# A change to a kernel

A Trainium2 kernel in Tile for eight cores. Each change is traced through the code before it is run; then its result is given, and at the end why.

## The inputs

From the reference program:

~~~python
D_MODEL = 1024
BATCH = 1
SEQ = 256
DEPTH = 2
CHUNK = 64
Q_BLOCK = 128
HEAD_DIM = 64
FOX_HEADS = 8
FOX_DIM = FOX_HEADS * HEAD_DIM
GLA_HEADS = 4
GLA_DK = 64
GLA_DV = 128
GLA_QK = GLA_HEADS * GLA_DK
GLA_V = GLA_HEADS * GLA_DV
GLA_RANK = 16
GLA_TAU = 16.0
MIX_WIDTH = FOX_DIM + GLA_V
IN_COLS = 3 * FOX_DIM + FOX_HEADS + 2 * GLA_QK + 2 * GLA_V + GLA_RANK
S5_GROUP = 16
S5_GROUPS = D_MODEL // S5_GROUP
S5_STATE = 64
D_FF = 2816
N_EXPERTS = 8
TOP_K = 2
EXPERT_FF = 2816
N_EVEN = (DEPTH + 1) // 2
N_ODD = DEPTH // 2
EPS = 1e-6
kernel_name = "fox_gla_s5_moe_adaln_hybrid"
~~~

The reference program's inputs, by name, type and shape, before any split over the cores:

~~~text
x: bfloat16 [1, 256, 1024]
c: bfloat16 [1, 1024]
e_norm_mix: bfloat16 [1, 1024]
e_mod_mix_w: bfloat16 [1, 1024, 3072]
e_mod_mix_b: bfloat16 [1, 3072]
e_w_in: bfloat16 [1, 1024, 3096]
e_fox_fb: bfloat16 [1, 8]
e_gla_w2: bfloat16 [1, 16, 256]
e_gla_b2: bfloat16 [1, 256]
e_gla_norm: bfloat16 [1, 128]
e_w_o: bfloat16 [1, 1024, 1024]
e_norm_ffn: bfloat16 [1, 1024]
e_mod_ffn_w: bfloat16 [1, 1024, 3072]
e_mod_ffn_b: bfloat16 [1, 3072]
e_ffn_gate: bfloat16 [1, 1024, 2816]
e_ffn_up: bfloat16 [1, 1024, 2816]
e_ffn_down: bfloat16 [1, 2816, 1024]
o_norm_mix: bfloat16 [1, 1024]
o_mod_mix_w: bfloat16 [1, 1024, 3072]
o_mod_mix_b: bfloat16 [1, 3072]
o_w_in: bfloat16 [1, 1024, 1024]
o_lam_re: bfloat16 [1, 64, 64]
o_lam_im: bfloat16 [1, 64, 64]
o_log_dt: bfloat16 [1, 64]
o_b_re: bfloat16 [1, 64, 64, 16]
o_b_im: bfloat16 [1, 64, 64, 16]
o_c_re: bfloat16 [1, 64, 16, 64]
o_c_im: bfloat16 [1, 64, 16, 64]
o_d_skip: bfloat16 [1, 1024]
o_w_glu: bfloat16 [1, 1024, 1024]
o_w_o: bfloat16 [1, 1024, 1024]
o_norm_ffn: bfloat16 [1, 1024]
o_mod_ffn_w: bfloat16 [1, 1024, 3072]
o_mod_ffn_b: bfloat16 [1, 3072]
o_router: bfloat16 [1, 1024, 8]
o_exp_gate: bfloat16 [1, 8, 1024, 2816]
o_exp_up: bfloat16 [1, 8, 1024, 2816]
o_exp_down: bfloat16 [1, 8, 2816, 1024]
final_norm: bfloat16 [1024]
~~~

## The kernel

This version passes the check below. Parts that the changes do not touch are left out, as marked.

~~~python
import math
import numpy as np
import concourse.bass as bass
from concourse import mybir
ALL = ("core_a", "core_b", "hbm")
GROUPS = [list(range(8))]
EPS = 1e-6
L = 8
NCH = 32
def input_shard_spec():
    col = (None, ALL)
    return {
        "e_norm_mix": col, "e_norm_ffn": col, "o_norm_mix": col, "o_norm_ffn": col,
        "o_d_skip": col, "final_norm": (ALL,),
        "e_w_o": (None, None, ALL), "o_w_in": (None, None, ALL),
        "o_w_glu": (None, None, ALL), "o_w_o": (None, None, ALL),
        "e_ffn_gate": (None, None, ALL), "e_ffn_up": (None, None, ALL),
        "e_ffn_down": (None, ALL, None),
        "e_fox_fb": col,
        "o_lam_re": (None, ALL, None), "o_lam_im": (None, ALL, None), "o_log_dt": col,
        "o_b_re": (None, ALL, None, None), "o_b_im": (None, ALL, None, None),
        "o_c_re": (None, ALL, None, None), "o_c_im": (None, ALL, None, None),
# ... lines 23 to 26 left out
def kernel(tc, ins, outs):
# ... lines 28 to 30 left out
    A = mybir.ActivationFunctionType
    O = mybir.AluOpType
    X = mybir.AxisListType
    V, S, G, T, SP = nc.vector, nc.scalar, nc.gpsimd, nc.tensor, nc.sync
    uid = [0]
    def nm(p="t"):
        uid[0] += 1
        return f"{p}{uid[0]}"
    pid = SP.partition_id()
    import contextlib
    with contextlib.ExitStack() as stack:
# ... lines 42 to 48 left out
        def open_pool(name, side="left", bufs=1):
            st = contextlib.ExitStack()
            pools[name] = (st, st.enter_context(tc.sbuf_pool(name=name, bufs=bufs, side=side, reuse_waits="tile")))
            return pools[name][1]
        def close_pool(name):
            pools[name][0].close()
        phase = [None]
        def C(shape, d=f32, n="c"):
            x = nm(n)
            return cp.tile(shape, d, name=x, tag=x)
        def W(shape, d=f32, tag=None):
            x = nm("w")
            return phase[0].tile(shape, d, name=x, tag=tag or x)
        def PS(tag, d=f32, cols=512):
            return psp.tile([128, cols], d, name=nm("ps"), tag=tag)
        def mm(out, lhsT, rhs, start, stop):
            return T.matmul(out, lhsT=lhsT, rhs=rhs, start=start, stop=stop, skip_group_check=True)
        def table(name):
            S.preload_act_table_set(name)
        act = S.activation
        def raw(t):
            return t[:].bitcast(dt.uint16) if t.dtype == f16 else t[:]
        def broadcast(pairs):
            with tc.collective(replica_groups=GROUPS, shared_outs=[d[:] for d, _ in pairs], sems=len(pairs)) as cc:
                ns = [cc.remote_dma_broadcast_einops(raw(d), raw(s_), remote_sem=cc.sems[i],
                                                     repeat="R p f -> S p R f")
                      for i, (d, s_) in enumerate(pairs)]
                for i, (d, _) in enumerate(pairs):
                    cc.wait_inc(cc.sems[i], ns[i], acquire=[d[:]])
        WL = 264
        def exchange(mh, ml):
            hh = rxp.tile([128, 8, mh.shape[1]], f16, name=nm("hh"), tag="rxh")
            hl = rxp.tile([128, 8, ml.shape[1]], f16, name=nm("hl"), tag="rxl")
            broadcast([(hh, mh), (hl, ml)])
            return hh, hl
        def alltoall(src, dst):
            with tc.collective(replica_groups=GROUPS, shared_outs=[dst[:]], sems=1) as cc:
                n = cc.remote_dma_broadcast_einops(dst[:], src[:], remote_sem=cc.sems[0],
                                                   rearrange="R P S F -> S P R F")
                cc.wait_inc(cc.sems[0], n, acquire=[dst[:]])
# ... lines 89 to 92 left out
        def P(pool, shape, d=f32):
            x = nm("p")
            return pool.tile(shape, d, name=x, tag=x)
        def Q5(shape, d=f32, tag=None):
            x = nm("q")
            return (pools["ffn"][1] if "ffn" in pools else ffnw).tile(shape, d, name=x, tag=tag or x)
        def S5(shape, d=f32, tag=None):
            x = nm("s")
            return s5p.tile(shape, d, name=x, tag=tag or x)
        table("natural_log_exp_and_others")
        win = ins["e_w_in"][0]
        def load_mod_w(name):
            w = mwp.tile([128, 8, 3, 128], bf16, name=nm("mw"), tag="mw")
            b = C([128, 3], bf16)
            h = (w, b, name)
            for s in range(2):
                load_mod_slice(h, s)
            SP.dma_start(out=b[:], in_=ins[name + "_b"][0].rearrange("(s n) -> n s", s=3)[bass.ds(pid * 128, 128), :])
            return h
        def load_mod_slice(h, s):
            w, _, name = h
            SP.dma_start(out=w[:, :, s, :], in_=ins[name + "_w"][0, :, bass.ds(pid * 128 + s * 1024, 128)]
                         .rearrange("(k p) n -> p k n", p=128))
        def vec(name):
            v = C([128, 1], bf16)
            ap = ins[name][:] if name == "final_norm" else ins[name][0]
            SP.dma_start(out=v[:], in_=ap.unsqueeze(1))
            return v
        def load_win(dst, off, n):
            SP.dma_start(out=dst, in_=win[:, bass.ds(off, n)].rearrange("(k p) n -> p k n", p=128))
        def load_sq(dst, name):
            SP.dma_start(out=dst[:], in_=ins[name][0].rearrange("(k p) n -> p k n", p=128))
        def hold(dst, after):
            V.tensor_copy(out=dst, in_=after)
        ccol = C([128, 8], bf16)
        SP.dma_start(out=ccol[:], in_=ins["c"][0].rearrange("(k p) -> p k", p=128))
        xs = C([128, 2, 128], bf16)
        xfull = W([128, 2, 1024], bf16)
        SP.dma_start(out=xfull[:], in_=ins["x"][0].rearrange("(i p) d -> p i d", p=128))
        SP.dma_start(out=xs[:], in_=ins["x"][0, :, bass.ds(pid * 128, 128)].rearrange("(i p) d -> p i d", p=128))
        mw_mix = load_mod_w("e_mod_mix")
        nw_mix = vec("e_norm_mix")
# ... lines 135 to 139 left out
        V.memset(wC[:], 0.0)
        SP.dma_start(out=wC[:, :, 0:16], in_=win[:, 3080:3096].rearrange("(k p) n -> p k n", p=128))
        load_win(wC[:, :, 32:33], pid + 1536, 1)
        load_win(wC[:, :, 64:128], pid * 64 + 2568, 64)
        load_win(wA[:, :, 0:64], pid * 64, 64)
        load_win(wA[:, :, 64:128], hp * 64 + 1544, 64)
        w2 = C([16, 64], bf16)
        SP.dma_start(out=w2[:], in_=ins["e_gla_w2"][0, :, bass.ds(hp * 64, 64)])
        b2 = C([128, 1], bf16)
        SP.dma_start(out=b2[64:128, :], in_=ins["e_gla_b2"][0, bass.ds(hp * 64, 64)].unsqueeze(1))
        fb = C([128, 1], bf16)
        SP.dma_start(out=fb[32:33, :], in_=ins["e_fox_fb"][:, :])
        ones = C([128, 128])
        V.memset(ones[:], 1.0)
        epsc = C([128, 1])
        V.memset(epsc[:], EPS)
        nhalf = C([128, 2])
        V.memset(nhalf[:], -0.5)
# ... lines 158 to 160 left out
        BA = Q5([128, 2, L, 4, 32], f16)
        CA = S5([128, 2, 4, L + 1, 32], f16)
        BB = Q5([128, 2, 4, 32], f16)
        KT = S5([128, L, 128], f16)
# ... lines 165 to 174 left out
        V.tensor_copy(out=c32[:], in_=ccol[:])
        ce = W([128, 8])
        V.tensor_scalar(out=ce[:], in0=c32[:], scalar1=-80.0, scalar2=None, op0=O.max)
        act(out=ce[:], in_=ce[:], func=A.Exp, scale=-1.0)
        V.tensor_scalar_add(ce[:], ce[:], 1.0)
        V.reciprocal(ce[:], ce[:])
# ... lines 181 to 183 left out
        V.tensor_copy(out=sc16[:, :, 0], in_=sc32[:])
        V.tensor_tensor(out=sc16[:, :, 1], in0=sc32[:], in1=sc16[:, :, 0], op=O.subtract)
        def mods_mm(h):
            w, b, _ = h
            p = PS("m")
            for s in range(2):
                for k in range(8):
                    mm(p[:, 2 * s:2 * s + 2], w[:, k, s, :], sc16[:, k, :], k == 0, k == 7)
            return p
        def mods_fin(h, p, normw):
            _, b, _ = h
            b1 = C([128, 1])
            V.tensor_scalar(out=b1[:], in0=b[:, 1:2], scalar1=1.0, scalar2=None, op0=O.add)
            t = C([128, 2])
            V.tensor_reduce(out=t[:], in_=p[:, 0:4].rearrange("p (s h) -> p s h", h=2), axis=X.X, op=O.add)
            a = C([128, 1])
            V.scalar_tensor_tensor(out=a[:], in0=t[:, 1:2], scalar=b1[:], in1=normw[:], op0=O.add, op1=O.mult)
            m = C([128, 1])
            V.tensor_tensor(out=m[:], in0=t[:, 0:1], in1=b[:, 0:1], op=O.add)
            return m, a
        def gate_mm(h):
            w, b, _ = h
            p = PS("m")
            for k in range(8):
                mm(p[:, 0:2], w[:, k, 2, :], sc16[:, k, :], k == 0, k == 7)
            return p
        def gate_fin(h, p):
            m = C([128, 1])
            V.tensor_reduce(out=m[:], in_=p[:, 0:2], axis=X.X, op=O.add)
            V.tensor_tensor(out=m[:], in0=m[:], in1=h[1][:, 2:3], op=O.add)
            return m
        def hilo2(mh, ml, src, scale=None):
            if scale is None:
                S.copy(out=mh[:], in_=src)
                V.tensor_tensor(out=ml[:, 0:256], in0=src, in1=mh[:], op=O.subtract)
            else:
                act(out=mh[:], in_=src, func=A.Copy, scale=scale)
                V.scalar_tensor_tensor(out=ml[:, 0:256], in0=src, scalar=scale, in1=mh[:], op0=O.mult,
                                       op1=O.subtract)
        def rstd_of(out, ss, n):
            act(out=out, in_=ss, func=A.Ln, scale=1.0 / n, bias=epsc[64:128, :])
            act(out=out, in_=out, func=A.Exp, scale=-0.5)
        def rstd_small(out, ss, n):
            V.tensor_scalar(out=out, in0=ss, scalar1=1.0 / n, scalar2=EPS, op0=O.mult, op1=O.add)
            G.tensor_tensor(out=out, in0=out, in1=nhalf[:], op=O.pow)
        wz = C([128, 512], bf16)
        V.memset(wz[:], 0.0)
        def warm(n, tag="m"):
            p = PS(tag) if n else None
            for _ in range(n):
                mm(p[:], wz[:, 0:128], wz[:], True, True)
        sq = W([128, 1024], bf16)
        ssx = W([128, 2])
        sq2 = W([128, 1024], bf16)
        act(out=sq[:], in_=xfull[:, 0, :], func=A.Square, accum_out=ssx[:, 0:1])
        V.scalar_tensor_tensor(out=sq2[:], in0=xfull[:, 1, :], scalar=1.0, in1=xfull[:, 1, :],
                               op0=O.mult, op1=O.mult, accum_out=ssx[:, 1:2])
        rx0 = W([128, 2])
        rstd_small(rx0[:], ssx[:], 1024.0)
        identb = C([128, 128], bf16)
        V.tensor_copy(out=identb[:], in_=ident[:])
        xn = W([128, 2, 128])
        for i in range(2):
            V.tensor_scalar(out=xn[:, i, :], in0=xs[:, i, :], scalar1=rx0[:, i:i + 1], scalar2=None, op0=O.mult)
        pt = PS("g")
        for i in range(2):
            T.transpose(pt[:, i * 128:(i + 1) * 128], xn[:, i, :], ident[:])
        ptx = PS("u", bf16, 1024)
        for i in range(2):
            T.transpose(ptx[:, i * 128:(i + 1) * 128], xs[:, i, :], identb[:])
        m_mix, a_mix = mods_fin(mw_mix, mods_mm(mw_mix), nw_mix)
        mh1, ml1 = W([128, 256], f16), W([128, 256], f16)
        act(out=mh1[:], in_=pt[:, 0:256], func=A.Identity, scale=a_mix[:], bias=m_mix[:])
        h32 = W([128, 256])
        V.tensor_scalar(out=h32[:], in0=pt[:, 0:256], scalar1=a_mix[:], scalar2=m_mix[:], op0=O.mult, op1=O.add)
        V.tensor_tensor(out=ml1[:], in0=h32[:], in1=mh1[:], op=O.subtract)
        warm(8)
        h1 = exchange(mh1, ml1)
        mneg = C([128, 128], bf16)
        G.affine_select(out=mneg[:], in_=zeros[:], pattern=[[-1, 128]], compare_op=O.is_ge, fill=-1e30,
                        base=0, channel_multiplier=1)
        G.affine_select(out=mc[:], in_=mc[:], pattern=[[1, 256]], compare_op=O.is_ge, fill=0.0,
                        base=0, channel_multiplier=-1)
        iota = C([128, 128])
        G.iota(iota[:], pattern=[[1, 128]], base=0, channel_multiplier=0,
               allow_small_or_imprecise_dtypes=True)
        trib = C([128, 128], bf16)
        G.affine_select(out=trib[:], in_=ones[:], pattern=[[1, 128]], compare_op=O.is_gt, fill=0.0,
                        base=0, channel_multiplier=-1)
        hold(wB[0:1, 0, 64:65], ml1[0:1, 0:1])
        lreb, limb, ldtb = C([128, 4], bf16), C([128, 4], bf16), C([128, 4], bf16)
        def load_two(dst, src):
            for two in range(2):
                SP.dma_start(out=dst[two * 64:two * 64 + 64], in_=src[two])
        load_win(wB[:, :, 64:128], hp * 64 + 1800, 64)
        load_win(wB[:, :, 0:64], pid * 64 + 512, 64)
        load_two(ldtb, [ins["o_log_dt"][0].rearrange("(gp two) -> two gp", two=2)[i].partition_broadcast(64)
                        for i in range(2)])
        load_win(wV[:, :, 64:128], pid * 64 + 2056 + 64 - (pid % 2) * 128, 64)
        load_two(lreb, ins["o_lam_re"][0].rearrange("(gp two) s -> two s gp", two=2))
        load_win(wV[:, :, 128:192], pid * 64 + 2056, 64)
        load_two(limb, ins["o_lam_im"][0].rearrange("(gp two) s -> two s gp", two=2))
        load_win(wV[:, :, 0:64], pid * 64 + 1024, 64)
        gn = C([128, 1], bf16)
        SP.dma_start(out=gn[64:128, :], in_=ins["e_gla_norm"][0, bass.ds((pid % 2) * 64, 64)].unsqueeze(1))
        mw_ffn = load_mod_w("e_mod_ffn")
        nw_ffn = vec("e_norm_ffn")
        br, bi = C([128, 4, 16], bf16), C([128, 4, 16], bf16)
        cnat = C([128, 2, 64], bf16)
        wo = C([128, 8, 128], bf16)
        SP.dma_start(out=wo[0:64, :, :], in_=ins["e_w_o"][0, 0:512, :].rearrange("(k p) n -> p k n", p=64))
        load_two(br, ins["o_b_re"][0].rearrange("(gp two) s k -> two s gp k", two=2))
        SP.dma_start(out=wo[64:128, :, :], in_=ins["e_w_o"][0, 512:1024, :].rearrange("(k p) n -> p k n", p=64))
        load_two(bi, ins["o_b_im"][0].rearrange("(gp two) s k -> two s gp k", two=2))
        load_mod_slice(mw_mix, 2)
        SP.dma_start(out=cnat[:, 0, :], in_=ins["o_c_re"][0].rearrange("g k s -> (g k) s"))
        SP.dma_start(out=cnat[:, 1, :], in_=ins["o_c_im"][0].rearrange("g k s -> (g k) s"))
        mw_s5 = load_mod_w("o_mod_mix")
        nw_s5 = vec("o_norm_mix")
        wg = P(ffnw, [128, 8, 384], bf16)
        wu = P(ffnw, [128, 8, 384], bf16)
        V.memset(wg[:, :, 352:384], 0.0)
        V.memset(wu[:, :, 352:384], 0.0)
        xT = C([128, 256])
        V.tensor_copy(out=xT[:], in_=ptx[:, 0:256])
        identh = C([128, 128], f16)
        V.tensor_copy(out=identh[:], in_=ident[:])
# ... lines 311 to 316 left out
        BAT = S5([128, 2 * L, 128], f16)
        def shift_cols(ml, m):
            V.tensor_copy(out=ml[:, 256:257], in_=m[:, 0:1])
            V.tensor_tensor(out=ml[:, 257:258], in0=m[:, 0:1], in1=ml[:, 256:257], op=O.subtract)
        def proj(p, wt, rows, h, n=256):
            for i in range(2):
                for k in range(8):
                    mm(p[0:rows, 0:n], wt[:, k, 0:rows], h[i][:, k, 0:n], i == 0 and k == 0, i == 1 and k == 7)
        pA, pB, pC = PS("g"), PS("u"), PS("y")
        proj(pC, wC, 128, h1)
        glr = W([16, 2, 256], f16)
        S.copy(out=glr[:, 0, :], in_=pC[0:16, 0:256])
        V.tensor_tensor(out=glr[:, 1, :], in0=pC[0:16, 0:256], in1=glr[:, 0, :], op=O.subtract)
        pL = PS("m")
        for i in range(2):
            for k in range(8):
                mm(pA[:, 0:256], wA[:, k, :], h1[i][:, k, 0:256], i == 0 and k == 0, i == 1 and k == 7)
            if i == 0:
                for h in range(2):
# ... lines 336 to 340 left out
        V.tensor_scalar(out=gc[g6, :], in0=pC[g6, 0:256], scalar1=-80.0, scalar2=None, op0=O.max)
        act(out=lat[g6, :], in_=pL[g6, 0:256], func=A.Abs, bias=b2[g6, :])
        act(out=lat[g6, :], in_=lat[g6, :], func=A.Exp, scale=-1.0)
        V.tensor_scalar(out=la[g6, :], in0=pL[g6, 0:256], scalar1=b2[g6, :], scalar2=0.0, op0=O.add, op1=O.min)
        act(out=lat[g6, :], in_=lat[g6, :], func=A.Ln, bias=1.0)
        cum = W([128, 256])
        bcum = W([128, 256])
        V.tensor_tensor(out=la[g6, :], in0=la[g6, :], in1=lat[g6, :], op=O.subtract)
        act(out=lt[f1, :], in_=pC[f1, 0:256], func=A.Abs, bias=fb[f1, :])
        V.tensor_tensor_scan(out=bcum[g6, :], data0=onesr[g6, :], data1=la[g6, :], initial=0.0,
                             op0=O.mult, op1=O.add)
        act(out=lt[f1, :], in_=lt[f1, :], func=A.Exp, scale=-1.0)
        act(out=lt[f1, :], in_=lt[f1, :], func=A.Ln, bias=1.0)
        NK = 4 * (L + 1)
        NB = 4 * NCH
# ... lines 356 to 363 left out
        G.tensor_add(den[:], den[:], dn2[:])
        act(out=dts[:], in_=ldtb[:], func=A.Exp)
        TWO_PI_HI, TWO_PI_LO, MAGIC = 6.28125, 2 * math.pi - 6.28125, 12582912.0
        def reduce_angle(t, n):
            qf_ = Q5([128, n])
            G.tensor_scalar(out=qf_[:], in0=t, scalar1=1.0 / (2 * math.pi), scalar2=MAGIC, op0=O.mult, op1=O.add)
            G.tensor_scalar(out=qf_[:], in0=qf_[:], scalar1=-MAGIC, scalar2=None, op0=O.add)
            qh = Q5([128, n])
            for c in (-TWO_PI_HI, -TWO_PI_LO):
                G.tensor_scalar(out=qh[:], in0=qf_[:], scalar1=c, scalar2=None, op0=O.mult)
                G.tensor_add(t, t, qh[:])
            G.tensor_scalar(out=t, in0=t, scalar1=3.1415925, scalar2=-3.1415925, op0=O.min, op1=O.max)
# ... lines 376 to 395 left out
        V.tensor_scalar(out=nref[g6, 0:3], in0=bcum[g6, 63:192:64], scalar1=-T16, scalar2=None, op0=O.mult)
        V.tensor_scalar(out=pref[g6, 0:3], in0=bcum[g6, 63:192:64], scalar1=T16, scalar2=None, op0=O.mult)
        V.tensor_scalar(out=lf[f1, :], in0=pC[f1, 0:256], scalar1=fb[f1, :], scalar2=0.0, op0=O.add, op1=O.min)
        eq, ek = W([128, 384]), W([128, 384])
        for j, c in enumerate((0, 2)):
            b = slice(j * 128, (j + 1) * 128)
            act(out=eq[g6, b], in_=bcum[g6, b], func=A.Exp, scale=T16, bias=nref[g6, c:c + 1])
            act(out=ek[g6, b], in_=bcum[g6, b], func=A.Exp, scale=-T16, bias=pref[g6, c:c + 1])
        act(out=eq[g6, 256:384], in_=bcum[g6, 128:256], func=A.Exp, scale=T16, bias=nref[g6, 1:2])
        act(out=ek[g6, 256:384], in_=bcum[g6, 0:128], func=A.Exp, scale=-T16, bias=pref[g6, 1:2])
        qg, kg = W([128, 384]), W([128, 384])
        BIG = 1e26
        kf = W([64, 256], f16)
        V.tensor_tensor(out=lf[f1, :], in0=lf[f1, :], in1=lt[f1, :], op=O.subtract)
# ... lines 410 to 413 left out
        V.tensor_tensor(out=qg[g6, 256:384], in0=eq[g6, 256:384], in1=pA[g6, 128:256], op=O.mult)
        V.tensor_tensor(out=kg[g6, 256:384], in0=ek[g6, 256:384], in1=pB[g6, 0:128], op=O.mult)
        act(out=qf[:], in_=pA[0:64, 0:256], func=A.Copy, scale=0.125)
        S.copy(out=kf[:], in_=pB[0:64, 0:256])
        V.tensor_tensor_scan(out=cum[f1, :], data0=onesr[f1, :], data1=lf[f1, :], initial=0.0,
                             op0=O.mult, op1=O.subtract)
        chi, clo = W([128, 256], f16), W([128, 256], f16)
        V.tensor_scalar(out=chi[f1, :], in0=cum[f1, :], scalar1=0.0625, scalar2=None, op0=O.mult)
        V.scalar_tensor_tensor(out=clo[f1, :], in0=cum[f1, :], scalar=0.0625, in1=chi[f1, :], op0=O.mult,
                               op1=O.subtract)
# ... lines 424 to 426 left out
        for i in range(2):
            pv = PS("y" if i == 0 else "m")
            pvs.append(pv)
            for h in range(2):
                for k in range(8):
                    mm(pv[:, 0:192], h1[h][:, k, i * 128:(i + 1) * 128], wV[:, k, :],
                       k == 0 and h == 0, k == 7 and h == 1)
        mh2, ml2 = C([128, 256], f16), C([128, WL], f16)
        pS = PS("y")
# ... lines 436 to 446 left out
        for i in range(2):
            S.copy(out=vf[:, i, :], in_=pvs[i][:, 0:64])
            S.copy(out=vg[:, i, :], in_=pvs[i][:, 64:192])
        act(out=eg[g6, :], in_=gc[g6, :], func=A.Exp, scale=-1.0)
        act(out=eg[g6, :], in_=eg[g6, :], func=A.Ln, bias=1.0)
        act(out=eg[g6, :], in_=eg[g6, :], func=A.Exp, scale=-1.0)
        negm, ssum = W([128, 2]), W([128, 2])
        pe = W([128, 2, 256], f16)
        osq = W([128, 256], bf16)
        for i in range(2):
            n = 128 * (i + 1)
            o = 0 if i == 0 else 128
            V.tensor_reduce(out=negm[:, i:i + 1], in_=pS[:, o:o + n], axis=X.X, op=O.max, negate=True)
        aT = W([128, 384], f16)
        V.tensor_tensor(out=aT[:, 0:256], in0=pG[:, 0:256], in1=mc[:], op=O.mult)
        V.tensor_tensor(out=aT[:, 256:384], in0=pG[:, 256:384], in1=mc[:, 0:128], op=O.mult)
# ... lines 463 to 465 left out
        for i in range(2):
            n = 128 * (i + 1)
            o = 0 if i == 0 else 128
            act(out=pe[:, i, 0:n], in_=pS[:, o:o + n], func=A.Exp, bias=negm[:, i:i + 1],
                accum_out=ssum[:, i:i + 1])
        act(out=osq[:], in_=pO[:, 0:256], func=A.Square)
        sg = W([128, 256])
        V.tensor_tensor(out=sg[g6, :], in0=eg[g6, :], in1=gc[g6, :], op=O.mult)
# ... lines 474 to 479 left out
            V.tensor_scalar(out=dgr[:, i, :], in0=identh[:], scalar1=rs[:, i:i + 1], scalar2=None, op0=O.mult)
        pT = PS("g")
        mm(pT[:, 0:128], pe[:, 0, 0:128], dgr[:, 0, :], True, True)
        mm(pT[:, 128:256], pe[:, 1, 0:128], dgr[:, 1, :], True, True)
        mm(pT[:, 256:384], pe[:, 1, 128:256], dgr[:, 1, :], True, True)
        pSS = PS("y")
        mm(pSS[:, 0:256], onesb[:], osq[:], True, True)
        pmf = mods_mm(mw_ffn)
        rg = W([128, 256])
        rstd_of(rg[g6, :], pSS[g6, 0:256], 128.0)
        warm(1, "u")
        pTs = W([128, 384], f16)
        V.tensor_copy(out=pTs[:], in_=pT[:, 0:384])
        mix = W([128, 256])
        V.scalar_tensor_tensor(out=mix[g6, :], in0=pO[g6, 0:256], scalar=gn[g6, :], in1=sg[g6, :],
                               op0=O.mult, op1=O.mult)
        pF = PS("g")
        mm(pF[0:64, 0:256], vf[:, 0, :], pTs[:, 0:256], True, False)
        mm(pF[0:64, 128:256], vf[:, 1, :], pTs[:, 256:384], False, True)
        V.tensor_tensor(out=mix[g6, :], in0=mix[g6, :], in1=rg[g6, :], op=O.mult)
        m_ffn, a_ffn = mods_fin(mw_ffn, pmf, nw_ffn)
        V.memset(ml2[:, 258:WL], 0.0)
        shift_cols(ml2, m_ffn)
        S.copy(out=mh2[g6, :], in_=mix[g6, :])
        S.copy(out=mh2[0:64, :], in_=pF[0:64, 0:256])
        V.tensor_tensor(out=ml2[g6, 0:256], in0=mix[g6, :], in1=mh2[g6, :], op=O.subtract)
        V.tensor_tensor(out=ml2[0:64, 0:256], in0=pF[0:64, 0:256], in1=mh2[0:64, :], op=O.subtract)
        warm(2, "u")
        pgmix, pms5 = gate_mm(mw_mix), mods_mm(mw_s5)
        pc = PS("g", bf16, 1024)
        for ri in range(2):
            for two in range(2):
                T.transpose(pc[two * 64:two * 64 + 64, ri * 128:(ri + 1) * 128], cnat[:, ri, :], identb[:])
        warm(6, "u")
        h2 = exchange(mh2, ml2)
        G.memset(KT[:], 0.0)
        hold(wg[0:1, 0, 0:1], ml2[0:1, 0:1])
        SP.dma_start(out=wg[:, :, 0:352], in_=ins["e_ffn_gate"][0].rearrange("(k p) n -> p k n", p=128))
        SP.dma_start(out=wu[:, :, 0:352], in_=ins["e_ffn_up"][0].rearrange("(k p) n -> p k n", p=128))
        act(out=mag[:], in_=xk[:], func=A.Exp)
        table("silu_and_others")
        g_mix = gate_fin(mw_mix, pgmix)
        m_s5, a_s5 = mods_fin(mw_s5, pms5, nw_s5)
        cT = Q5([128, 2, 4, 16])
        for two in range(2):
            sl = slice(two * 64, two * 64 + 64)
            V.tensor_copy(out=cT[sl, :, :, :], in_=pc[sl, 0:256]
                          .rearrange("p (ri gp two k) -> p ri gp two k", ri=2, gp=4, two=2)[:, :, :, two, :])
        trig = S5([128, 2, NK + NB])
        shalf = Q5([128, NK + NB])
        act(out=trig[:, 0, :], in_=ang[:], func=A.Sin)
        act(out=shalf[:], in_=ang[:], func=A.Sin, scale=0.5)
        V.tensor_mul(shalf[:], shalf[:], shalf[:])
        V.tensor_scalar(out=trig[:, 1, :], in0=shalf[:], scalar1=-2.0, scalar2=1.0, op0=O.mult, op1=O.add)
        pre_, pim_ = Q5([128, 4, L + 1]), Q5([128, 4, L + 1])
        V.tensor_mul(pre_[:], mag[:], trig[:, 1, 0:NK].rearrange("p (g k) -> p g k", g=4))
        V.tensor_mul(pim_[:], mag[:], trig[:, 0, 0:NK].rearrange("p (g k) -> p g k", g=4))
        cc2, ss2 = S5([128, 2, NB]), S5([128, 2, NB])
        rho = S5([128, 4, NCH])
        def tables():
            for h in range(2):
                V.tensor_copy(out=cc2[:, h, :], in_=trig[:, 1, NK:])
            V.tensor_copy(out=ss2[:, 0, :], in_=trig[:, 0, NK:])
            V.tensor_scalar(out=ss2[:, 1, :], in0=trig[:, 0, NK:], scalar1=-1.0, scalar2=None, op0=O.mult)
            V.tensor_copy(out=rho[:], in_=mag[:, :, L:L + 1].to_broadcast([128, 4, NCH]))
            V.memset(rho[:, :, 0:1], 0.0)
        def norm_message(a, shm, early=False):
            mh, ml = C([128, 260 if early else 256], f16), C([128, WL], f16)
            sqt = C([128, 256], bf16)
            act(out=mh[:, 0:256], in_=xT[:], func=A.Copy, scale=a[:])
            V.tensor_tensor(out=sqt[:], in0=xT[:], in1=xT[:], op=O.mult)
            pss = PS("m")
            for i in range(2):
                mm(pss[:, i:i + 1], sqt[:, i * 128:(i + 1) * 128], onesb[:, 0:1], True, True)
            V.memset(ml[:, 256:WL], 0.0)
            if shm is not None:
                shift_cols(ml, shm)
            V.tensor_copy(out=mh[:, 256:260].bitcast(f32) if early else ml[:, 260:264].bitcast(f32), in_=pss[:, 0:2])
            V.scalar_tensor_tensor(out=ml[:, 0:256], in0=xT[:], scalar=a[:], in1=mh[:, 0:256], op0=O.mult,
                                   op1=O.subtract)
            return mh, ml
        def rstd_bcast(rx, early=False):
            ss = C([128, 2])
            V.tensor_reduce(out=ss[:], in_=(rx[0][:, :, 256:260] if early else rx[1][:, :, 260:264]).bitcast(f32).rearrange("p r i -> p i r"),
                            axis=X.X, op=O.add)
            r = C([128, 2])
            rstd_small(r[:], ss[:], 1024.0)
            dg = C([128, 2, 128])
            V.tensor_tensor(out=dg[:], in0=ident[:].unsqueeze(1).to_broadcast([128, 2, 128]),
                            in1=r[:].unsqueeze(2).to_broadcast([128, 2, 128]), op=O.mult)
            return dg
        def rstd_mm(dg):
            p = PS("m")
            mm(p[:, 0:256], ones[:], dg[:].rearrange("p i t -> p (i t)"), True, True)
            rb = C([128, 256])
            S.copy(out=rb[:], in_=p[:, 0:256])
            return rb
        def slab(tag, wt, src):
            p = PS(tag)
            proj(p, wt, 128, src)
            return p
        py = slab("y", wo, h2)
        V.scalar_tensor_tensor(out=xT[:], in0=py[:, 0:256], scalar=g_mix[:], in1=xT[:], op0=O.mult, op1=O.add)
        warm(4)
        mh3, ml3 = norm_message(a_ffn, m_s5)
        pbias = PS("m")
        for g, wt in enumerate((wg, wu)):
            for f in range(3):
                j = (g * 3 + f) * 2
                for k in range(8):
                    mm(pbias[:, j:j + 2], wt[:, k, f * 128:(f + 1) * 128], h2[1][:, k, 256:258], k == 0, k == 7)
        warm(4)
        h3 = exchange(mh3, ml3)
        close_pool("early")
        phase[0] = open_pool("ffn", "right")
        es = {"g": ins["o_exp_gate"][0, 0].rearrange("(k p) n -> p k n", p=128),
              "u": ins["o_exp_up"][0, 0].rearrange("(k p) n -> p k n", p=128),
              "d": ins["o_exp_down"][0, 0].rearrange("(f p) n -> p f n", p=128)}
        Wg, Wu, Wd = [], [], []
        plan = [(c, i) for i in range(11) for c in "gud"]
        slot = [0]
        def expert_load(n, after):
            for i in range(n):
                which, q = plan.pop(0)
                lst = {"g": Wg, "u": Wu, "d": Wd}[which]
                n_ = slot[0]
                slot[0] += 1
                pool = wgp if n_ < 11 else pools["expu" if n_ < 22 else "expd" if n_ < 31 else "expd2"][1]
                shape = [128, 2, 1024] if which == "d" else [128, 8, 256]
                t = pool.tile(shape, bf16, name=f"W{which}{q}", tag=f"W{which}{q}")
                lst.append(t)
                if i == 0:
                    hold(t[0:1, 0, 0:1], after)
                src = es[which][:, 2 * q:2 * q + 2, :] if which == "d" else es[which][:, :, q * 256:(q + 1) * 256]
                SP.dma_start(out=t[:], in_=src)
        wi5, wgl, wo5 = S5([128, 8, 128], bf16), S5([128, 8, 128], bf16), S5([128, 8, 128], bf16)
        wd = P(pools["ffn"][1], [128, 3, 1024], bf16)
        hold(wd[0:1, 0, 0:1], ml3[0:1, 0:1])
        for f in range(3):
            r = min(128, 352 - f * 128)
            SP.dma_start(out=wd[0:r, f, :], in_=ins["e_ffn_down"][0, f * 128:f * 128 + r, :])
        load_sq(wi5, "o_w_in")
        load_mod_slice(mw_ffn, 2)
        load_mod_slice(mw_s5, 2)
        mw_moe = load_mod_w("o_mod_ffn")
        load_mod_slice(mw_moe, 2)
        nw_moe = vec("o_norm_ffn")
        load_sq(wgl, "o_w_glu")
        load_sq(wo5, "o_w_o")
        dsk = vec("o_d_skip")
        routb = C([128, 8], bf16)
        SP.dma_start(out=routb[:], in_=ins["o_router"][0])
        fnw = vec("final_norm")
        eh8 = nc.inline_tensor(np.eye(8, dtype="float32"), name="onehot8")
        eh = C([128, 8])
        SP.dma_start(out=eh[:], in_=eh8[bass.ds(pid, 1), :].to_broadcast([128, 8]))
        expert_load(3, ml3[0:1, 0:1])
        def cmul_parts(ar, ai, cr_, ci_, shape):
            t = [Q5(shape) for i in range(4)]
            return t, [lambda e: e.tensor_mul(t[0][:], ar, cr_), lambda e: e.tensor_mul(t[1][:], ai, ci_),
                       lambda e: e.tensor_mul(t[2][:], ar, ci_), lambda e: e.tensor_mul(t[3][:], ai, cr_)]
        sh = [128, 4, L + 1, 16]
        tCA, mCA = cmul_parts(pre_[:].unsqueeze(3).to_broadcast(sh), pim_[:].unsqueeze(3).to_broadcast(sh),
                              cT[:, 0].unsqueeze(2).to_broadcast(sh), cT[:, 1].unsqueeze(2).to_broadcast(sh), sh)
        for o in mCA:
            o(G)
        t1, t2, nr = Q5([128, 4]), Q5([128, 4]), Q5([128, 4])
        fre, fim = Q5([128, 4]), Q5([128, 4])
        V.tensor_scalar(out=nr[:], in0=pre_[:, :, 1], scalar1=-1.0, scalar2=None, op0=O.add)
        ni = pim_[:, :, 1]
        V.tensor_mul(t1[:], nr[:], lre[:])
        V.tensor_mul(t2[:], ni, lim[:])
        V.tensor_add(t1[:], t1[:], t2[:])
        V.tensor_mul(fre[:], t1[:], den[:])
        V.tensor_mul(t1[:], ni, lre[:])
        V.tensor_mul(t2[:], nr[:], lim[:])
        V.tensor_sub(t1[:], t1[:], t2[:])
        V.tensor_mul(fim[:], t1[:], den[:])
        bbr, bbi = Q5([128, 4, 16]), Q5([128, 4, 16])
        sh = [128, 4, 16]
        tb, ops = cmul_parts(fre[:].unsqueeze(2).to_broadcast(sh), fim[:].unsqueeze(2).to_broadcast(sh), br[:], bi[:],
                             sh)
        for o in ops:
            o(V)
        V.tensor_sub(bbr[:], tb[0][:], tb[1][:])
        V.tensor_add(bbi[:], tb[2][:], tb[3][:])
        halves = [(slice(two * 64, two * 64 + 64), slice(two * 16, two * 16 + 16)) for two in range(2)]
        for sl, ks in halves:
            V.tensor_copy(out=BB[sl, 0, :, ks], in_=bbr[sl])
            V.tensor_copy(out=BB[sl, 1, :, ks], in_=bbi[sl])
        bias = W([128, 6])
        V.tensor_reduce(out=bias[:], in_=pbias[:, 0:12].rearrange("p (j h) -> p j h", h=2), axis=X.X, op=O.add)
        fact = W([128, 3, 2, 256], f16)
        def gate_up(f):
            fo = f * 128
            pg, pu = PS("g"), PS("u")
            for h in range(2):
                for p, wt in ((pg, wg), (pu, wu)):
                    for k in range(8):
                        mm(p[:, 0:256], wt[:, k, fo:fo + 128], h3[h][:, k, 0:256], k == 0 and h == 0, k == 7 and h == 1)
            return pg, pu
        def glu_out(f, pg, pu, rb):
            gt, ut = W([128, 256], tag=f"gt{f % 2}"), W([128, 256], tag=f"ut{f % 2}")
            V.tensor_tensor(out=gt[:], in0=pg[:, 0:256], in1=rb[:], op=O.mult)
            act(out=gt[:], in_=gt[:], func=A.Silu, bias=bias[:, f:f + 1])
            V.tensor_tensor(out=ut[:], in0=pu[:, 0:256], in1=rb[:], op=O.mult)
            V.scalar_tensor_tensor(out=ut[:], in0=ut[:], scalar=bias[:, 3 + f:4 + f], in1=gt[:], op0=O.add,
                                   op1=O.mult)
            S.copy(out=fact[:, f, 0, :], in_=ut[:])
            V.tensor_tensor(out=fact[:, f, 1, :], in0=ut[:], in1=fact[:, f, 0, :], op=O.subtract)
        def down(f, t0=0, t1=256):
            r = 96 if f == 2 else 128
            for j in range(8):
                o = (j % 2) * 256
                for h in range(2):
                    mm(yps[j // 2][:, o + t0:o + t1], wd[0:r, f, j * 128:(j + 1) * 128], fact[0:r, f, h, t0:t1],
                       f == 0 and h == 0 and j % 2 == 0, f == 2 and h == 1)
        dg3 = rstd_bcast(h3)
        pgu0 = gate_up(0)
        rb = rstd_mm(dg3)
        yps = [PS("y"), PS("y"), PS("m"), PS("m")]
        pgu1 = gate_up(1)
        glu_out(0, *pgu0, rb)
        sh = [128, L, 4, 16]
        lp = [t[:, :, 0:L].rearrange("p g l -> p l g").unsqueeze(3).to_broadcast(sh) for t in (pre_, pim_)]
        tBA, mBA = cmul_parts(lp[0], lp[1], bbr[:].unsqueeze(1).to_broadcast(sh), bbi[:].unsqueeze(1).to_broadcast(sh),
                              sh)
        for o in mBA:
            o(G)
        for sl, ks in halves:
            V.tensor_sub(CA[sl, 0, :, :, ks], tCA[0][sl], tCA[1][sl])
            V.scalar_tensor_tensor(out=CA[sl, 1, :, :, ks], in0=tCA[2][sl], scalar=-1.0, in1=tCA[3][sl],
                                   op0=O.mult, op1=O.subtract)
        down(0)
        glu_out(1, *pgu1, rb)
        pgu2 = gate_up(2)
        for sl, ks in halves:
            G.tensor_sub(BA[sl, 0, :, :, ks], tBA[0][sl], tBA[1][sl])
        for sl, ks in halves:
            V.tensor_add(BA[sl, 1, :, :, ks], tBA[2][sl], tBA[3][sl])
        down(1)
        glu_out(2, *pgu2, rb)
        parts, prxs = [], []
        for hf in range(2):
            ts = slice(hf * 128, hf * 128 + 128)
            down(2, hf * 128, hf * 128 + 128)
            part, prx = W([128, 8, 128]), W([128, 8, 128])
            for q in range(4):
                (S.copy if q % 2 else V.tensor_copy)(out=part[:, 2 * q:2 * q + 2, :], in_=yps[q][:]
                                                     .rearrange("p (j t) -> p j t", j=2)[:, :, ts])
            parts.append(part)
            prxs.append(prx)
        with tc.collective(replica_groups=GROUPS, shared_outs=[p[:] for p in prxs], sems=2) as cc:
            ns = [cc.remote_dma_broadcast_einops(prxs[i][:], parts[i][:], remote_sem=cc.sems[i],
                                                 rearrange="R P S F -> S P R F") for i in range(2)]
            for i in range(2):
                cc.wait_inc(cc.sems[i], ns[i], acquire=[prxs[i][:]])
        expert_load(1, parts[1][0:1, 7, 0:1])
        table("gelu_apprx_tanh_and_others")
        tables()
        pgf, pgs = gate_mm(mw_ffn), gate_mm(mw_s5)
        ysum = W([128, 256])
        V.tensor_reduce(out=ysum[:, 0:128], in_=prxs[0][:].rearrange("p r t -> p t r"), axis=X.X, op=O.add)
        g_ffn = gate_fin(mw_ffn, pgf)
        g_s5 = gate_fin(mw_s5, pgs)
# ... lines 745 to 758 left out
        warm(4, "u")
        V.tensor_reduce(out=ysum[:, 128:256], in_=prxs[1][:].rearrange("p r t -> p t r"), axis=X.X, op=O.add)
        V.scalar_tensor_tensor(out=xT[:], in0=ysum[:], scalar=g_ffn[:], in1=xT[:], op0=O.mult, op1=O.add)
        mh5, ml5 = norm_message(a_s5, None, True)
        pb5 = PS("m")
        for k in range(8):
            mm(pb5[:, 0:2], wi5[:, k, :], h3[1][:, k, 256:258], k == 0, k == 7)
        warm(6)
        h5 = exchange(mh5, ml5)
# ... lines 768 to 770 left out
        V.tensor_copy(out=BAT[:, 0:L, :].rearrange("p l s -> p (l s)"), in_=pb[0][:])
# ... lines 772 to 779 left out
        bias5 = W([128, 1])
        V.tensor_reduce(out=bias5[:], in_=pb5[:, 0:2], axis=X.X, op=O.add)
        dsk3 = W([128, 1])
        V.tensor_copy(out=dsk3[:], in_=dsk[:])
        dg5 = rstd_bcast(h5, True)
        pu5, prb = PS("g"), PS("m")
        for i in range(2):
            for k in range(8):
                mm(pu5[:, 0:256], wi5[:, k, :], h5[i][:, k, 0:256], i == 0 and k == 0, i == 1 and k == 7)
            if i == 0:
                mm(prb[:, 0:256], ones[:], dg5[:].rearrange("p i t -> p (i t)"), True, True)
# ... lines 791 to 793 left out
        V.tensor_tensor(out=u32[:], in0=pu5[:, 0:256], in1=rb5[:], op=O.mult)
        expert_load(4, u32[0:1, 0:1])
        u16 = W([128, NCH, L], f16)
        for g in range(4):
            r = slice(g * 32, (g + 1) * 32)
            o = u16m[r, g, :, :].rearrange("p n j -> p (n j)")
            if g % 2:
                act(out=o, in_=u32[r, :], func=A.Identity, bias=bias5[r, :])
            else:
                V.tensor_scalar(out=o, in0=u32[r, :], scalar1=bias5[r, :], scalar2=None, op0=O.add)
        act(out=u16[:].rearrange("p n j -> p (n j)"), in_=u32[:], func=A.Identity, bias=bias5[:])
        du = W([128, 256])
        V.tensor_scalar(out=du[:], in0=u32[:], scalar1=bias5[:], scalar2=dsk3[:], op0=O.add, op1=O.mult)
# ... lines 807 to 819 left out
        V.tensor_tensor(out=t_c[:], in0=pv2, in1=cc2[:], op=O.mult)
        V.tensor_tensor(out=t_s[:, 0, :], in0=pv2[:, 1, :], in1=ss2[:, 0, :], op=O.mult)
        V.tensor_tensor(out=t_s[:, 1, :], in0=pv2[:, 0, :], in1=ss2[:, 1, :], op=O.mult)
        V.tensor_tensor(out=t_c[:], in0=t_c[:], in1=t_s[:], op=O.add)
# ... lines 824 to 827 left out
        V.tensor_tensor(out=t_s[:, 0, :], in0=wsc[:, 1, :], in1=ss2[:, 1, :], op=O.mult)
        V.tensor_tensor(out=t_s[:, 1, :], in0=wsc[:, 0, :], in1=ss2[:, 0, :], op=O.mult)
        V.tensor_tensor(out=t_c[:], in0=wsc[:], in1=cc2[:], op=O.mult)
        sst = W([128, 2, 4, NCH], f16)
        V.tensor_tensor(out=sst[:].rearrange("p r g n -> p r (g n)"), in0=t_c[:], in1=t_s[:], op=O.add)
# ... lines 833 to 838 left out
        V.tensor_tensor(out=y32[:], in0=py5[:, 0:256], in1=du[:], op=O.add)
# ... lines 840 to 845 left out
        V.tensor_tensor(out=ml6[:, 0:256], in0=yg[:], in1=mh6[:], op=O.subtract)
# ... lines 847 to 849 left out
        V.tensor_scalar(out=yg[:], in0=yg[:], scalar1=0.5, scalar2=None, op0=O.mult)
        r32 = C([128, 8])
        V.tensor_copy(out=r32[:], in_=routb[:])
        aR = C([128, 8])
        V.tensor_scalar(out=aR[:], in0=r32[:], scalar1=a_moe[:], scalar2=None, op0=O.mult)
        shb = C([128, 128])
        V.tensor_scalar(out=shb[:], in0=ones[:], scalar1=m_moe[:, 0:1], scalar2=None, op0=O.mult)
        fn32 = C([128, 1])
        V.tensor_copy(out=fn32[:], in_=fnw[:])
        pz = slab("g", wgl, h6)
        shk = C([128, 8])
        V.tensor_reduce(out=shk[:], in_=h6[1][:, :, 256:258], axis=X.X, op=O.add)
        expert_load(1, shk[0:1, 0:1])
        ze = W([128, 256])
        act(out=ze[:], in_=pz[:, 0:256], func=A.Tanh, scale=0.5)
        y2 = W([128, 256])
        V.scalar_tensor_tensor(out=y2[:], in0=ze[:], scalar=1.0, in1=yg[:], op0=O.add, op1=O.mult)
# ... lines 867 to 871 left out
        NP = 26
# ... lines 873 to 877 left out
        V.scalar_tensor_tensor(out=xT[:], in0=po[:, 0:256], scalar=g_s5[:], in1=xT[:], op0=O.mult, op1=O.add)
# ... lines 879 to 882 left out
        xa8 = W([128, 256], f16)
        act(out=xa8[:], in_=xT[:], func=A.Copy, scale=a_moe[:])
        sq8 = W([128, 256], bf16)
        V.tensor_tensor(out=sq8[:], in0=xT[:], in1=xT[:], op=O.mult)
# ... lines 887 to 895 left out
        V.tensor_copy(out=msg8[:, 256:MW8].bitcast(f32), in_=p8[:, 0:NP])
# ... lines 897 to 904 left out
        pay = W([128, NP])
        V.tensor_reduce(out=pay[:], in_=h8[:, :, 256:MW8].bitcast(f32).rearrange("p r i -> p i r"), axis=X.X,
                        op=O.add)
        r8 = W([128, 2])
        rstd_small(r8[:], pay[:, 0:2], 1024.0)
        lg = W([128, 2, 8])
        top = W([128, 2, 8])
# ... lines 912 to 922 left out
        V.tensor_tensor(out=selb[:], in0=lown[:], in1=top[:, :, 1], op=O.is_ge)
        V.tensor_tensor(out=sel[:], in0=lown[:], in1=top[:, :, 1], op=O.is_ge)
        srs = W([128, 2])
        V.tensor_tensor(out=srs[:], in0=sel[:], in1=r8[:], op=O.mult)
# ... lines 927 to 932 left out
        V.tensor_copy(out=pos[:], in_=ppos[:, 0:2])
        NF = 22
        gate = W([128, 2])
        cnt = W([1, 2], i32)
        def gate_and_count():
            d12 = W([128, 2])
            V.tensor_tensor(out=d12[:], in0=top[:, :, 0], in1=top[:, :, 1], op=O.subtract)
            sg2 = W([128, 2])
            act(out=sg2[:], in_=d12[:], func=A.Tanh, scale=0.5)
            is1 = W([128, 2])
            V.tensor_tensor(out=is1[:], in0=lown[:], in1=top[:, :, 0], op=O.is_ge)
            V.tensor_scalar(out=is1[:], in0=is1[:], scalar1=2.0, scalar2=-1.0, op0=O.mult, op1=O.add)
            V.tensor_tensor(out=gate[:], in0=sg2[:], in1=is1[:], op=O.mult)
            V.tensor_scalar(out=gate[:], in0=gate[:], scalar1=0.5, scalar2=0.5, op0=O.mult, op1=O.add)
            V.tensor_tensor(out=gate[:], in0=gate[:], in1=sel[:], op=O.mult)
        part8 = W([128, 8, 256], f16)
        slots = T.shape_register(0)
        def expert_pass(ps_):
# ... lines 951 to 963 left out
            for kk in range(2):
# ... lines 965 to 970 left out
                for k4 in range(4):
                    k = kk * 4 + k4
                    if k % 2:
                        act(out=hg[:, k, :], in_=ph_[:, k4 * 128:(k4 + 1) * 128], func=A.Identity,
                                     bias=shk[:, k:k + 1])
                    else:
                        V.tensor_scalar(out=hg[:, k, :], in0=ph_[:, k4 * 128:(k4 + 1) * 128],
# ... lines 978 to 983 left out
            def gate_up_pair(q):
                pgu = fixed[q % 4] if ps_ == 0 else PS("g" if q % 2 else "u")
                for h, wt in enumerate((Wg[q], Wu[q])):
                    for f in range(2):
                        for k in range(8):
                            po_, ri_ = pgu[:, h * 256 + f * 128:h * 256 + (f + 1) * 128], hg[:, k, :]
                            if ps_ == 0:
                                po_, ri_ = po_.shape_from_register(slots), ri_.shape_from_register(slots)
                            mm(po_, wt[:, k, f * 128:(f + 1) * 128], ri_, k == 0, k == 7)
                ex = W([128, 256], tag=f"ex{q % 2}")
                act(out=ex[:], in_=pgu[:, 0:256], func=A.Silu)
# ... lines 995 to 997 left out
            def down_pair(q):
                for f in range(2):
                    for hh, py_ in ((0, py0), (1, py1)):
                        mm(py_[:], acts[q][:, f, :], Wd[q][:, f, hh * 512:(hh + 1) * 512], q == 0 and f == 0,
                           q == NF // 2 - 1 and f == 1)
            for q in range(NF // 2):
                gate_up_pair(q)
# ... lines 1005 to 1041 left out
        V.scalar_tensor_tensor(out=xT[:], in0=ysum8[:, 0:256], scalar=g_moe[:], in1=xT[:], op0=O.mult,
                               op1=O.add)
        xf = W([128, 256], tag="xa")
        V.tensor_scalar(out=xf[:], in0=xT[:], scalar1=fn32[:], scalar2=None, op0=O.mult)
# ... lines 1046 to 1055 left out
        V.tensor_copy(out=msg9[:, 256:260].bitcast(f32), in_=p9[:, 0:2])
        h9 = rxp.tile([128, 8, 260], f16, name="h9", tag="rxl")
        broadcast([(h9, msg9)])
        ss9 = W([128, 2])
        V.tensor_reduce(out=ss9[:], in_=h9[:, :, 256:260].bitcast(f32).rearrange("p r i -> p i r"), axis=X.X,
                        op=O.add)
        r9 = W([128, 2])
        rstd_small(r9[:], ss9[:], 1024.0)
        ob = W([128, 2, 8, 128], bf16)
        for i in range(2):
            V.tensor_scalar(out=ob[:, i, :, :], in0=h9[:, :, i * 128:(i + 1) * 128], scalar1=r9[:, i:i + 1],
                            scalar2=None, op0=O.mult)
            SP.dma_start(out=outs[0][0, i * 128:(i + 1) * 128, :], in_=ob[:, i, :, :].rearrange("p r d -> p (r d)"))
        close_pool("moe")
        close_pool("expd2")
# ... lines 1071 to 1073 left out
~~~

## The check

Each version is built for the chip and then run in the instruction-level simulator with its race detector on. The run must end, and the outputs must be finite and agree with the reference within bounds. A version can fail by a data race, a semaphore race, a deadlock, NaN or inf, wrong values, a read of memory that it has not written, or a refusal by the build. The simulator fills memory that was never written with NaN and refuses most reads of bytes that still belong to an earlier tile. Tile gives a tile its slot at its first write; tiles of one tag take their slots in the order in which the code first writes them, while other ready work may be reordered; a deadlock over slots is found when the kernel is built.

## Change 1, to the kernel above

~~~diff
--- before.py
+++ after.py
@@ -239,7 +239,8 @@
         V.scalar_tensor_tensor(out=sq2[:], in0=xfull[:, 1, :], scalar=1.0, in1=xfull[:, 1, :],
                                op0=O.mult, op1=O.mult, accum_out=ssx[:, 1:2])
         rx0 = W([128, 2])
-        rstd_small(rx0[:], ssx[:], 1024.0)
+        act(out=rx0[:], in_=ssx[:], func=A.Ln, scale=1.0 / 1024.0, bias=epsc[:])
+        act(out=rx0[:], in_=rx0[:], func=A.Exp, scale=-0.5)
         identb = C([128, 128], bf16)
         V.tensor_copy(out=identb[:], in_=ident[:])
         xn = W([128, 2, 128])
@@ -515,7 +516,6 @@
         G.memset(KT[:], 0.0)
         hold(wg[0:1, 0, 0:1], ml2[0:1, 0:1])
         SP.dma_start(out=wg[:, :, 0:352], in_=ins["e_ffn_gate"][0].rearrange("(k p) n -> p k n", p=128))
-        SP.dma_start(out=wu[:, :, 0:352], in_=ins["e_ffn_up"][0].rearrange("(k p) n -> p k n", p=128))
         act(out=mag[:], in_=xk[:], func=A.Exp)
         table("silu_and_others")
         g_mix = gate_fin(mw_mix, pgmix)
@@ -583,11 +583,12 @@
         warm(4)
         mh3, ml3 = norm_message(a_ffn, m_s5)
         pbias = PS("m")
-        for g, wt in enumerate((wg, wu)):
+        def bias_mm(p, off, wt):
             for f in range(3):
-                j = (g * 3 + f) * 2
                 for k in range(8):
-                    mm(pbias[:, j:j + 2], wt[:, k, f * 128:(f + 1) * 128], h2[1][:, k, 256:258], k == 0, k == 7)
+                    mm(p[:, off + 2 * f:off + 2 * f + 2], wt[:, k, f * 128:(f + 1) * 128], h2[1][:, k, 256:258],
+                       k == 0, k == 7)
+        bias_mm(pbias, 0, wg)
         warm(4)
         h3 = exchange(mh3, ml3)
         close_pool("early")
@@ -614,7 +615,8 @@
                 SP.dma_start(out=t[:], in_=src)
         wi5, wgl, wo5 = S5([128, 8, 128], bf16), S5([128, 8, 128], bf16), S5([128, 8, 128], bf16)
         wd = P(pools["ffn"][1], [128, 3, 1024], bf16)
-        hold(wd[0:1, 0, 0:1], ml3[0:1, 0:1])
+        hold(wu[0:1, 0, 0:1], ml3[0:1, 0:1])
+        SP.dma_start(out=wu[:, :, 0:352], in_=ins["e_ffn_up"][0].rearrange("(k p) n -> p k n", p=128))
         for f in range(3):
             r = min(128, 352 - f * 128)
             SP.dma_start(out=wd[0:r, f, :], in_=ins["e_ffn_down"][0, f * 128:f * 128 + r, :])
@@ -668,15 +670,17 @@
             V.tensor_copy(out=BB[sl, 0, :, ks], in_=bbr[sl])
             V.tensor_copy(out=BB[sl, 1, :, ks], in_=bbi[sl])
         bias = W([128, 6])
-        V.tensor_reduce(out=bias[:], in_=pbias[:, 0:12].rearrange("p (j h) -> p j h", h=2), axis=X.X, op=O.add)
+        V.tensor_reduce(out=bias[:, 0:3], in_=pbias[:, 0:6].rearrange("p (j h) -> p j h", h=2), axis=X.X, op=O.add)
         fact = W([128, 3, 2, 256], f16)
+        def proj_f(wt, p, f, h):
+            for k in range(8):
+                mm(p[:, 0:256], wt[:, k, f * 128:(f + 1) * 128], h3[h][:, k, 0:256], k == 0 and h == 0,
+                   k == 7 and h == 1)
         def gate_up(f):
-            fo = f * 128
             pg, pu = PS("g"), PS("u")
-            for h in range(2):
-                for p, wt in ((pg, wg), (pu, wu)):
-                    for k in range(8):
-                        mm(p[:, 0:256], wt[:, k, fo:fo + 128], h3[h][:, k, 0:256], k == 0 and h == 0, k == 7 and h == 1)
+            for p, wt in ((pg, wg), (pu, wu)):
+                for h in range(2):
+                    proj_f(wt, p, f, h)
             return pg, pu
         def glu_out(f, pg, pu, rb):
             gt, ut = W([128, 256], tag=f"gt{f % 2}"), W([128, 256], tag=f"ut{f % 2}")
@@ -695,10 +699,19 @@
                     mm(yps[j // 2][:, o + t0:o + t1], wd[0:r, f, j * 128:(j + 1) * 128], fact[0:r, f, h, t0:t1],
                        f == 0 and h == 0 and j % 2 == 0, f == 2 and h == 1)
         dg3 = rstd_bcast(h3)
-        pgu0 = gate_up(0)
+        pgu0, pgu1 = (PS("g"), PS("u")), (PS("g"), PS("u"))
+        for h in range(2):
+            for f, p in ((0, pgu0[0]), (1, pgu1[0])):
+                proj_f(wg, p, f, h)
         rb = rstd_mm(dg3)
         yps = [PS("y"), PS("y"), PS("m"), PS("m")]
-        pgu1 = gate_up(1)
+        for f, p in ((0, pgu0[1]), (1, pgu1[1])):
+            for h in range(2):
+                proj_f(wu, p, f, h)
+            if f == 0:
+                bias_mm(p, 256, wu)
+        V.tensor_reduce(out=bias[:, 3:6], in_=pgu0[1][:, 256:262].rearrange("p (j h) -> p j h", h=2), axis=X.X,
+                        op=O.add)
         glu_out(0, *pgu0, rb)
         sh = [128, L, 4, 16]
         lp = [t[:, :, 0:L].rearrange("p g l -> p l g").unsqueeze(3).to_broadcast(sh) for t in (pre_, pim_)]
~~~

### Trace

1. The diff, in order.
 - Hunk 1: `rx0` (W, [128,2] f32) comes from two ScalarE activations, the first with bias `epsc`, instead of `rstd_small`.
 - Hunk 2: the `wu` load after exchange 2 goes; the `wg` hold and load stay.
 - Hunk 3: `bias_mm(p, off, wt)` replaces the double loop; only `wg` is run into `pbias` columns 0:6.
 - Hunk 4: `hold(wd...)` becomes `hold(wu...)`, and the `wu` load follows it on SP, ahead of the three `wd` loads.
 - Hunk 5: `bias[:, 0:3]` is reduced from `pbias`; `proj_f` is new; `gate_up` finishes pg before pu.
 - Hunk 6: passes 0 and 1 are interleaved over two "g" and two "u" tiles; the `wu` bias goes to columns 256:262 of `pgu0[1]` and is reduced to `bias[:, 3:6]`.

2. Hunk 1, values. `out = Ln(ss/1024 + eps)`, then `Exp(-0.5 * that)`, gives (mean + eps)^-0.5, the same as the old pow. `ssx` column 0 comes from the Square's `accum_out` and column 1 from VectorE; both precede. `epsc` is filled by `V.memset(epsc[:], EPS)` for 128 partitions, and the input and output also span 128. The in-place second activation is a same-engine read after write that Tile tracks. Is the table right? `table("natural_log_exp_and_others")` is loaded at the top, and the switch to `silu_and_others` comes only after exchange 2. The Trainium skill's ScalarE page says that set has both exp and ln. Its error budget for exp, 400 ULP, is about 5e-5 relative, well below the bf16 of the input. Closed.

3. Hunks 2 and 4, who writes `wu` before its first read. `V.memset(wu[:, :, 352:384], 0.0)` is the first write and covers the padding columns. `hold(wu[0:1, 0, 0:1], ml3[0:1, 0:1])` writes one element, and the DMA then covers `wu[:, :, 0:352]`, that element included; 352 + 32 = 384, with all 128 partitions and 8 k. Write after write puts the DMA behind the hold. The first reader is now `proj_f(wu, p, 0, 0)` in hunk 6, later in the code than the DMA. No reader remains between the old and new load places, since the pbias loop lost its `wu` half. `wu` lives in `ffnw`, and the passing version reads it in `gate_up(2)`, beyond this place. Complete data under the right name.

4. `wd` without its hold. The hold wrote one element that the f=0 DMA overwrote, so no value is lost. The first write of `wd` is now `SP.dma_start(out=wd[0:r, f, :], ...)`. It lies in the "ffn" pool, opened after `close_pool("early")` with `reuse_waits="tile"`. Does the DMA itself wait for earlier tiles in those bytes? Tile attaches slot waits to a tile's first writer, and a DMA can be that writer: in `expert_load` only `i == 0` is held, so other tiles begin with a DMA. For f=2, r = min(128, 96) = 96, and `down` reads `wd[0:96, 2, ...]`. Rows 96 to 127 stay unread.

5. Waits on SP: the `wu` DMA waits for the hold, the hold for `ml3`, and `ml3` for xT and m_s5. None of these needs `wu` or anything queued behind it on SP: `py` uses `wo` and `h2`, and m_s5 uses `mw_s5`, both loaded earlier. No ring passes through the queue.

6. Hunk 3, columns. f=0,1,2 with off 0 give 0:2, 2:4, 4:6, formerly g=0's j = 0, 2, 4. `pbias[:, 0:6]` viewed as (j h) with h=2 yields 3 columns for `bias[:, 0:3]`. All six are written. The start of each pair clears bits in the whole bank, but the preceding pair is finished and its data stays.

7. Hunk 6, the g banks. Trip h=0, f=0: `pgu0[0]`, k=0 starts. h=0, f=1: `pgu1[0]` starts. h=1 adds to `pgu0[0]` and then `pgu1[0]`, ending at k=7. Two open groups interleave; do their starts clear one another? Each tile is [128,512] f32 = 2048 bytes, one bank, and the tiles are different, so they sit in different banks. The PSUM page's clearing stops at the bank.

8. The u banks. For f=0, h=0 and h=1 run 16 matmuls into `pgu0[1][:, 0:256]`, start only at h=0,k=0, and finish. Then `bias_mm(p, 256, wu)` starts at 256:258, 258:260 and 260:262. Those starts clear the has_written bits over 0:256 too. Does any later matmul add into 0:256? The next trip, f=1, uses `pgu1[1]`, and nothing else writes `pgu0[1]`. The Trainium skill's PSUM page says bits are cleared and data is not, so the up result survives. Columns 256:262 are six, reduced in pairs to `bias[:, 3:6]`, matching `bias[:, 3 + f:4 + f]` in `glu_out`. A start inside a used bank is harmless only because the first group is closed, which it is.

9. PSUM access overlap: VectorE reads `pgu0[1]` for the bias and then for `ut`. Both come after PE's last write to that tile, and Tile serializes two engines on one bank. ScalarE's `Silu` reads `gt` in SBUF, and its bias column 0 comes from the first reduce.

10. Slots. `yps = [PS("y"), PS("y"), PS("m"), PS("m")]`, all alive together, shows two slots per tag for y and m; the old code held `pgu0` and `pgu1` together, showing two for g and u. First writes: g takes `pgu0[0]`, then `pgu1[0]`; u takes `pgu0[1]`, then `pgu1[1]`, the order of the PS calls. `pgu2` follows `glu_out(0)`, which frees the first of each. The m tag runs pbias, warm, `rstd_mm`, then yps at `down(0)`; pbias is freed by the first reduce, which needs only `wg` and `h2`. No wait points forward.

11. The lifetime of `h2`: `bias_mm(p, 256, wu)` reads `h2[1][:, k, 256:258]` after `h3 = exchange(mh3, ml3)`. Both use `rxp` tag "rxl". With one slot, h3's first write would need h2's release, that release needs this read, and the read follows `proj_f(wu, p, 0, ...)` on `h3` in the same bank: a cycle found at build. With two slots, h1 and h3 share one and h2 and h5 the other; h5 comes after `bias_mm`, so all closes. The opening of `rxp` lies in left-out lines 42 to 48, so its count is not printed. The other reads of h1, h2 and h3 in the printed lines precede the next exchange, so they do not show the count. This stays open without being a shown fault.

12. `gate_up(2)` in the new order: pg gets h=0,1 complete, then pu. Both sums have the same 16 terms each and start once. The columns f*128 = 256 to 384 include the zeroed padding. The names `f`, `p` and `h` rebound at kernel level are parameters or loop locals in the helper closures `proj_f`, `bias_mm` and `glu_out`.

13. Weighing: the values, banks, PSUM slots and SBUF writers all close. The riskiest new access is the late read of `h2[1]`, harmless if "rxl" has two slots and a build deadlock if it has one. Next is the start inside `pgu0[1]`, closed by `k == 7 and h == 1` ending the up group first. No printed line shows a failure, so the forecast is that the version passes, with the slot count as the remaining doubt.

Verdict before the run: it passes the check (chance of passing: 75 in 100).

### Result

The version passed the check.

## Why change 1 passed

A near version read memory that it had not written, or went out of bounds:

~~~text
concourse.bass_interp.WorkerFailure: Worker process crashed during simulation: 1 (exit code 1), 2 (exit code 1), 3 (exit code 1), 4 (exit code 1), 5 (exit code 1), 6 (exit code 1), 7 (exit code 1), 8 (exit code 1)
Worker 1 raised RuntimeError: Attempt to read data for sbuf tensor p68_309 (id: 69) accessed memory that's uninitialized
(The other workers' errors are in this exception's `raised`, and on stderr.)
~~~

From that version to this one:

~~~diff
--- before.py
+++ after.py
@@ -584,9 +584,10 @@
         mh3, ml3 = norm_message(a_ffn, m_s5)
         pbias = PS("m")
-        for g, wt in enumerate((wg, wu)):
+        def bias_mm(p, off, wt):
             for f in range(3):
-                j = (g * 3 + f) * 2
                 for k in range(8):
-                    mm(pbias[:, j:j + 2], wt[:, k, f * 128:(f + 1) * 128], h2[1][:, k, 256:258], k == 0, k == 7)
+                    mm(p[:, off + 2 * f:off + 2 * f + 2], wt[:, k, f * 128:(f + 1) * 128], h2[1][:, k, 256:258],
+                       k == 0, k == 7)
+        bias_mm(pbias, 0, wg)
         warm(4)
         h3 = exchange(mh3, ml3)
@@ -670,5 +671,5 @@
             V.tensor_copy(out=BB[sl, 1, :, ks], in_=bbi[sl])
         bias = W([128, 6])
-        V.tensor_reduce(out=bias[:], in_=pbias[:, 0:12].rearrange("p (j h) -> p j h", h=2), axis=X.X, op=O.add)
+        V.tensor_reduce(out=bias[:, 0:3], in_=pbias[:, 0:6].rearrange("p (j h) -> p j h", h=2), axis=X.X, op=O.add)
         fact = W([128, 3, 2, 256], f16)
         def proj_f(wt, p, f, h):
@@ -708,4 +709,8 @@
             for h in range(2):
                 proj_f(wu, p, f, h)
+            if f == 0:
+                bias_mm(p, 256, wu)
+        V.tensor_reduce(out=bias[:, 3:6], in_=pgu0[1][:, 256:262].rearrange("p (j h) -> p j h", h=2), axis=X.X,
+                        op=O.add)
         glu_out(0, *pgu0, rb)
         sh = [128, L, 4, 16]
~~~

The moved load is the weak place. `wu` gets only `V.memset(wu[:, :, 352:384], 0.0)` early. Columns 0:352 arrive after exchange 3, behind `hold(wu[0:1, 0, 0:1], ml3[0:1, 0:1])`.

The near version had the same late load, but its pbias loop still ran over `(wg, wu)` before `h3 = exchange(mh3, ml3)`, so its `wu` half multiplied columns that nothing had written. The message names sbuf tensor `p68_309`; names with `p` come from `P(...)`, and `wu` is the only such tensor whose reads differ between the two versions. Tile orders accesses by the order in which the code makes them, so a load written later cannot serve an earlier read. The simulator fills unwritten memory with NaN and refuses the read.

The differing lines remove that read. `bias_mm(pbias, 0, wg)` touches only `wg`, whose load stands before it. `bias_mm(p, 256, wu)` stands after the load and after `proj_f(wu, p, f, h)`. Each reduce follows its own matmuls: `pbias[:, 0:6]` fills bias columns 0:3, `pgu0[1][:, 256:262]` fills 3:6.

In the kernel before the change the `wu` load before the pbias loop protected the same read. The rule, write before read in code order, comes from the check and the message.

On a chip. No chip run of this version is shown, and a pass in the simulator leaves that open.

The trace in hindsight. Step 3 decided it: "the pbias loop lost its `wu` half" is what separates the two versions. Step 8 rightly adds that the late starts clear bits, not the finished data at columns 0:256.

Step 10, "the old code held `pgu0` and `pgu1` together, showing two for g and u", does not follow: the old `pgu1` matmuls could have waited for `glu_out(0)`. The four `yps` tiles, accumulated over the same passes, point to two slots for y and m without proving it, and `PS` sets no count per tag; the pool's opening is left out.

Step 11 rested on that same left-out part. The pass settles its doubt: the build found no slot cycle, so "rxl" likely has at least two slots.

To carry over. When a weight load is moved later in a Tile kernel, list every read of that tile between the old and the new place, small bias matmuls included, and check that each moved behind the load or lost that operand.
